# Staging the early V loads through a landing pool, with SBUF budgets and load pacing retuned

A Trainium2 kernel in Tile, reviewed for correctness before it was run.

## The reference

~~~python
import numpy as np
def setup_inputs():
    batch, n_heads, seq_len, head_dim = 4, 8, 1024, 64
    return {
        "q": np.random.randn(batch, n_heads, seq_len, head_dim).astype(np.float32) * 0.1,
        "k": np.random.randn(batch, n_heads, seq_len, head_dim).astype(np.float32) * 0.1,
        "v": np.random.randn(batch, n_heads, seq_len, head_dim).astype(np.float32) * 0.1,
        "bias": np.random.randn(1, 1, seq_len, seq_len).astype(np.float32) * 0.1,
    }
def reference(q: np.ndarray, k: np.ndarray, v: np.ndarray, bias: np.ndarray) -> np.ndarray:
    head_dim = q.shape[-1]
    scale = 1.0 / np.sqrt(head_dim)
    scores = scale * np.matmul(q, k.transpose(0, 1, 3, 2))
    scores = scores + bias
    scores_max = np.max(scores, axis=-1, keepdims=True)
    attn = np.exp(scores - scores_max) / (np.sum(np.exp(scores - scores_max), axis=-1, keepdims=True) + 1e-8)
    return np.matmul(attn, v).astype(np.float32)
import numpy as _np_drawn
_drawn = setup_inputs
def setup_inputs():
    _np_drawn.random.seed(101306910)
    return _drawn()
~~~

## The kernel before

This version passed the check below.

~~~python
from contextlib import ExitStack
import concourse.bass as bass
import concourse.tile as tile
from concourse import mybir
from concourse.masks import make_identity
from concourse._compat import with_exitstack
F32 = mybir.dt.float32
BF = mybir.dt.bfloat16
ACTF = mybir.ActivationFunctionType
ALU = mybir.AluOpType
I32, U32, I16, U16 = mybir.dt.int32, mybir.dt.uint32, mybir.dt.int16, mybir.dt.uint16
@with_exitstack
def kernel_body(
    ctx: ExitStack,
    tc: tile.TileContext,
    q: bass.AP,
    k: bass.AP,
    v: bass.AP,
    bias: bass.AP,
    out: bass.AP,
):
    nc = tc.nc
    B, H, S, D = q.shape
    P = 128
    NCH = S // P
    D1 = D + 1
    NP = B * H // 2
    scale = 1.0 / (D ** 0.5)
    qf = q.rearrange("b (g t) (p c) d -> (b g) p t (c d)", t=2, p=P)
    kf = k.rearrange("b (g t) (p c) d -> (b g) p t (c d)", t=2, p=P)
    vf = v.rearrange("b (g t) (p c) d -> (b g) p t c d", t=2, p=P)
    of = out.rearrange("b h (p c) d -> p (b h) c d", p=P)
    bf_ = bias.rearrange("a b (p c) k -> p (a b c) k", p=P)
    GROUPS = (7, 9)
    SPLIT, EARLY = 2, 7
    RING = 9
    LANDS = 5
    NE = 15
    C0 = 3
    SIDE, SIDES = 3, 1
    consts = ctx.enter_context(tc.tile_pool(name="consts", bufs=1))
    land = ctx.enter_context(tc.tile_pool(name="land", bufs=LANDS))
    side = ctx.enter_context(tc.tile_pool(name="side", bufs=SIDES))
    kq = ctx.enter_context(tc.tile_pool(name="kq", bufs=RING))
    ep = ctx.enter_context(tc.tile_pool(name="ep", bufs=NE))
    op = ctx.enter_context(tc.tile_pool(name="op", bufs=5))
    dp = ctx.enter_context(tc.tile_pool(name="dp", bufs=2))
    dy = ctx.enter_context(tc.tile_pool(name="dy", bufs=3))
    de = ctx.enter_context(tc.tile_pool(name="de", bufs=2))
    small = ctx.enter_context(tc.tile_pool(name="small", bufs=4))
    ps_s = ctx.enter_context(tc.tile_pool(name="ps_s", bufs=1, space=bass.MemoryType.PSUM))
    ps_x = ctx.enter_context(tc.tile_pool(name="ps_x", bufs=1, space=bass.MemoryType.PSUM))
    ident = consts.tile([P, P], BF)
    ident8 = consts.tile([P, P], BF)
    warm = consts.tile([P, 1], F32)
    tick = consts.tile([1, 1], BF)
    sgn = consts.tile([P, 1], F32)
    olast = consts.tile([P, 1, D], F32)
    qs = consts.tile([P, NCH, P], BF)
    qz = [consts.tile([P, NCH, P], BF, name=f"qz{x}") for x in range(2)]
    zeros = ep.tile([P, NCH, P], BF, name="E")[:, :4].rearrange("p c q -> p (c q)")
    braw = consts.tile([P, NCH, S], BF)
    VR = 24
    vall = consts.tile([P, VR, NCH, D1], BF)
    b0f = dp.tile([P, S], F32, name="df")
    q0f = dy.tile([P, S], I32, name="dy").bitcast(F32)[:, :2 * C0 * D].rearrange("p (t c d) -> p t c d", t=2, d=D)
    k0f = dp.tile([P, S], F32, name="df").rearrange("p (t c d) -> p t c d", t=2, d=D)
    places = [ps_s.tile([P, 2, 512], F32, name=f"pl{x}") for x in range(3)]
    slots = []
    round_of = []
    first_pair, split_pair, group_of = set(), set(), {}
    pr0 = 0
    for g, n in enumerate(GROUPS):
        heads = list(range(2 * pr0, 2 * (pr0 + n)))
        rounds = []
        a = (len(heads) * 2 // 3 + 1) // 2 * 2
        tail = [(2, c, h, h == heads[a]) for c in (3, 4) for h in heads[a:]]
        assert len(tail) <= a
        middle = [[(0, 3, h, h == heads[0]), (1, 4, h, h == heads[0])] + tail[i:i + 1] for i, h in enumerate(heads[:a])]
        ends = [[[(x, c + x, h, h == heads[0] and (go or g == 0)) for x in range(3)] for h in heads]
                for go, c in enumerate((5, 0) if g % 2 else (0, 5))]
        rounds = ends[0] + middle + ends[1]
        first_pair.add(pr0)
        group_of[pr0] = g
        split_pair.add(heads[a] // 2)
        for r in rounds:
            round_of += [len(slots)] * len(r)
            slots += r
        pr0 += n
    NS = len(slots)
    assert sorted(x[1:3] for x in slots) == sorted((c, h) for c in range(NCH) for h in range(2 * NP))
    first_slot = {}
    last_slot = {}
    for s, x in enumerate(slots):
        first_slot.setdefault(x[2] // 2, s)
        last_slot[x[2] // 2] = s
    before = {}
    at_place = {}
    for s, x in enumerate(slots):
        before[s] = at_place.get(x[0])
        at_place[x[0]] = s
    dslots = set()
    PLAN = (49, 52, 56, 71, 87, 97, 107, 120, 137, 149, 157, 160, 171, 176, 187, 194, 208, 216, 226, 230,
            240)
    raws, lands, arrs = {}, {}, {}
    BESIDE = (0, 1)
    def beside(pr, x):
        raws[pr, x, 0] = t = land.tile([P, 2, NCH, D], BF, name="qk"[x] + "16").rearrange(
            "p t c d -> p (t c d)").rearrange("p (c t d) -> p c t d", t=2, d=D)
        for y in range(2):
            nc.gpsimd.dma_start(out=t[:, :, y, :], in_=(qf, kf)[x][pr][:, y].rearrange("p (c d) -> p c d", d=D))
        return t[:1, NCH - 1, 1, D - 1:]
    def load_k(pr):
        if pr >= EARLY and 1 in BESIDE:
            return beside(pr, 1)
        lands[pr, 1, 0] = t = land.tile([P, 2, NCH, D], BF, name="k16")
        nc.gpsimd.dma_start(out=t.rearrange("p t c d -> p t (c d)"), in_=kf[pr])
        return t[:1, 1, NCH - 1, D - 1:]
    def load_q(pr, cs):
        if pr >= EARLY and 0 in BESIDE:
            return beside(pr, 0)
        t = consts.tile([P, 2, NCH - C0, D], BF, name=f"qrest{pr}") if cs.start else land.tile([P, 2, NCH, D], BF, name="q16")
        lands[pr, 0, cs.start] = t
        to = t[:, :, :cs.stop - cs.start, :]
        nc.gpsimd.dma_start(out=to.rearrange("p t c d -> p t (c d)"),
                            in_=qf[pr][:, :, cs.start * D:cs.stop * D])
        return to[:1, 1, cs.stop - cs.start - 1, D - 1:]
    def load_b(c):
        nc.gpsimd.dma_start(out=braw[:, c, :], in_=bf_[:, c, :])
        return braw[:1, c, S - 1:]
    def load_v(pr):
        for t in range(2):
            nc.gpsimd.dma_start(out=vall[:, (2 * pr + t) % VR, :, :D], in_=vf[pr][:, t])
        return vall[:1, (2 * pr + 1) % VR, NCH - 1, D - 1:D]
    def arrays(pr):
        if pr not in arrs:
            t = {x: kq.tile([P, NCH, P], BF, name=x) for x in (("ko", "ke", "qo", "qe") if pr else ("ko", "qo"))}
            if pr in split_pair:
                t["qs"] = qs
            if pr in first_pair:
                t["qz"] = qz[group_of[pr] % 2]
            arrs[pr] = t
        return arrs[pr]
    def linked(pr):
        return pr + 1 < NP
    def transposes(pr, which, c0, n, tag, px=None):
        if px is None:
            px = ps_x.tile([P, n, P], BF, tag=tag, name="px")
        for c in range(n):
            if (pr, which, c0) in raws:
                nc.tensor.transpose(px[:, c, :], raws[pr, which, c0][:, c].rearrange("p t d -> p (t d)"), ident[:])
                continue
            for t in range(2):
                nc.tensor.transpose(px[t * D:(t + 1) * D, c, :], lands[pr, which, c0][:, t, c, :], ident[:],
                                    tile_position=(0, t * D))
        return px
    def copy_out(pr, which, c0, n, px):
        t = arrays(pr)
        cs = slice(c0, c0 + n)
        if which:
            nc.vector.tensor_copy(t["ko"][:, cs, :], px[:])
        else:
            nc.vector.tensor_scalar(t["qo"][:, cs, :], px[:], sgn[:], None, op0=ALU.mult)
    def double(pr, which, c0, n, part, w):
        t = arrays(pr)
        cs = slice(c0, c0 + n)
        rows = slice(D, P) if part == 1 else slice(0, D)
        to = arrays(pr + 1) if part == 1 else t
        if which:
            w.tensor_copy(to["ke"][rows, cs, :], t["ko"][rows, cs, :])
        else:
            w.tensor_scalar(to[("qe", "qe", "qs", "qz")[part]][rows, cs, :], t["qo"][rows, cs, :], -1.0, 1.0,
                            op0=ALU.mult, op1=ALU.mult)
    def set_beside(pr, which):
        t = side.tile([P, NCH, 2, D], BF, name="side")
        nc.vector.tensor_copy(t.rearrange("p c t d -> p t c d"), lands[pr, which, 0][:])
        raws[pr, which, 0] = t
    def negate(pr):
        t = raws[pr, 0, 0].rearrange("p t c d -> p (t c d)").rearrange("p (c x) -> p c x", x=P)
        nc.vector.tensor_scalar(t, arrs[pr]["qo"][:], -1.0, 1.0, op0=ALU.mult, op1=ALU.mult)
        return t
    def parts(pr, which):
        return ([0] if pr else []) + ([1] if linked(pr) else []) + (
            [] if which else [2] * (pr in split_pair) + [3] * (pr in first_pair))
    def operands(s):
        x, c, h, start = slots[s]
        pr = h // 2
        t = arrs[pr]
        if start:
            return t["ko"], t["qz"] if pr in first_pair else t["qs"]
        return (t["ko"], t["qo"]) if h % 2 else (t["ke"], t["qe"])
    def fill_half(s, b, what):
        x, c, h, start = slots[s]
        kk, qq = operands(s)
        for i in range(4):
            kc = 4 * b + i
            to = places[x][:, b, i * P:(i + 1) * P]
            if what == "b":
                nc.tensor.matmul(to, braw[:, c, :].rearrange("p (kp kc) -> p kc kp", kc=NCH)[:, kc, :], ident8[:],
                                 start=i == 0, stop=False, skip_group_check=True)
            else:
                nc.tensor.matmul(to, kk[:, kc, :], qq[:, c, :], start=False, stop=True, skip_group_check=True)
    def fill(s):
        for what in "bs" if slots[s][3] and s > 1 else "s":
            for b in range(2):
                fill_half(s, b, what)
    etile = {}
    def exp(s, i=0, n=2):
        if i == 0:
            etile[s] = ep.tile([P, NCH, P], BF, name="E")
        e = etile[s].rearrange("p (b c) q -> p b (c q)", b=2)
        nc.scalar.activation(e[:, i:i + n].rearrange("p b x -> p (b x)"),
                             places[slots[s][0]][:, i:i + n].rearrange("p b x -> p (b x)"), ACTF.Exp, scale=scale)
    LOG2E = 1.4426950408889634
    N = NCH * P
    GU, GP, GQ = 0.8694881564, 6.765011344, -6.638109413
    def d_steps(s):
        t = {}
        w = nc.vector
        def fixed():
            t["y"] = dy.tile([P, N], I32, name="dy")
            t["lo"] = t["y"].bitcast(U16).rearrange("p (q w) -> p q w", w=2)[:, :, 0]
            w.tensor_scalar(t["y"][:], places[slots[s][0]].rearrange("p b x -> p (b x)"), scale * LOG2E * 65536.0,
                            127.0 * 65536.0, op0=ALU.mult, op1=ALU.add)
        def frac():
            t["f"] = dp.tile([P, N], F32, name="df")
            w.tensor_scalar(t["f"][:], t["lo"], GU / 65536.0, None, op0=ALU.mult)
        def inner():
            w.scalar_tensor_tensor(t["f"][:], t["f"][:], GP, t["f"][:], op0=ALU.add, op1=ALU.mult)
        def outer():
            w.scalar_tensor_tensor(t["f"][:], t["f"][:], GQ, t["f"][:], op0=ALU.add, op1=ALU.mult)
        def last():
            etile[s] = de.tile([P, NCH, P], BF, name="de")
            w.scalar_tensor_tensor(etile[s].bitcast(U16).rearrange("p c q -> p (c q)"), t["y"][:], 1.0 / 512.0, t["f"][:],
                                   op0=ALU.mult, op1=ALU.add)
        return [(1140, fixed), (655, frac), (1135, inner), (1135, outer), (1135, last)]
    bank = {}
    def av(group, b, tag):
        if b not in bank:
            bank[b] = [ps_x.tile([P, 7, D1], F32, tag=tag, name="po"), []]
        po, units = bank[b]
        j = len(units)
        units += group
        for kc in range(NCH):
            for i, s in enumerate(group):
                nc.tensor.matmul(po[:, j + i, :], etile[s][:, kc, :], vall[:, slots[s][2] % VR, kc, :],
                                 start=j + i + kc == 0, stop=kc == NCH - 1, skip_group_check=True)
    def joined(units):
        out, left = [], list(range(len(units)))
        while left:
            best = left[:1]
            for j in left[1:]:
                run, dj = [left[0], j], j - left[0]
                dc, dh = (units[j][i] - units[left[0]][i] for i in range(2))
                if min(dc, dh) < 0 or dc and dh:
                    continue
                while run[-1] + dj in left and units[run[-1] + dj] == (units[run[-1]][0] + dc, units[run[-1]][1] + dh):
                    run.append(run[-1] + dj)
                best = max(best, run, key=len)
            left = [j for j in left if j not in best]
            (c, h), (c1, h1) = units[best[0]], units[best[-1]]
            k = len(best) - 1
            to = of[:, h, c:c1 + 1:max(1, (c1 - c) // max(1, k)), :] if h == h1 else of[:, h:h1 + 1:(h1 - h) // k, c, :]
            out.append((to, slice(best[0], best[-1] + 1, best[1] - best[0] if k else 1)))
        return out
    def evac(b):
        po, units = bank[b]
        n = len(units)
        rs = small.tile([P, 7, 1], F32, name="rs")
        nc.vector.reciprocal(rs[:, :n, :], po[:, :n, D:D1])
        ob = olast if n == 1 else op.tile([P, 7, D], F32, name="ob")
        nc.vector.tensor_tensor(ob[:, :n, :], po[:, :n, :D], rs[:, :n, :].to_broadcast([P, n, D]), op=ALU.mult)
        return [(to, ob[:, js]) for to, js in joined([slots[u][1:3] for u in units])]
    with tc.manual_schedule():
        half = NCH // 2
        nc.sync.dma_start(out=q0f[:], in_=qf[0][:, :, :C0 * D].rearrange("p t (c d) -> p t c d", d=D))
        nc.scalar.dma_start(out=b0f[:], in_=bf_[:, 0, :])
        for i in range(2):
            nc.sync.dma_start(out=k0f[:, :, i * half:(i + 1) * half].rearrange("p t c d -> p t (c d)"),
                              in_=kf[0][:, :, i * half * D:(i + 1) * half * D])
        nc.vector.memset(zeros, 0.0)
        nc.vector.memset(warm[:], 0.0)
        nc.vector.memset(sgn[:D, :], -1.0)
        nc.vector.memset(sgn[D:, :], 1.0)
        nc.scalar.activation(warm[:], warm[:], ACTF.Exp)
        make_identity(nc, ident[:])
        nc.gpsimd.memset(qz[0][D:, :, :], 0.0)
        nc.gpsimd.memset(qs[D:, :, :], 0.0)
        for c in (1, 2):
            load_b(c)
        load_k(1)
        load_q(1, slice(0, C0))
        load_k(2)
        load_q(2, slice(0, NCH))
        load_v(0)
        for i in range(10):
            nc.tensor.matmul(places[2][:, 0, :], zeros[:, :P], zeros, start=True, stop=True)
        cast = [de.tile([P, NCH, P], BF, name="de").rearrange("p c (t d) -> p c t d", d=D) for i in range(2)]
        qr0 = raws[0, 0, 0] = cast[0][:, half:half + C0]
        kr0 = [x[:, :half] for x in cast]
        raws[0, 1, 0], raws[0, 1, half] = kr0
        t0 = arrays(0)
        nc.vector.memset(vall[:, :, :, D:D1], 1.0)
        nc.vector.memset(qz[1][D:, :, :], 0.0)
        nc.vector.tensor_scalar(ident8[:], ident[:], 1.0 / scale, None, op0=ALU.mult)
        nc.vector.tensor_copy(qr0.rearrange("p c t d -> p t c d"), q0f[:])
        nc.vector.tensor_copy(kr0[0].rearrange("p c t d -> p t c d"), k0f[:, :, :half])
        nc.scalar.copy(braw[:, 0, :], b0f[:])
        nc.scalar.copy(kr0[1].rearrange("p c t d -> p t c d"), k0f[:, :, half:])
        pq = transposes(0, 0, 0, C0, "xa")
        pk = transposes(0, 1, 0, half, "xb")
        pk2 = places[2].bitcast(BF)[:, 1, :half * P].rearrange("p (c x) -> p c x", x=P)
        nc.vector.tensor_scalar(t0["qz"][:D, :C0, :], pq[:D], 1.0, None, op0=ALU.mult)
        copy_out(0, 1, 0, half, pk)
        for i in range(2):
            fill_half(0, i, "b")
        transposes(0, 1, half, half, None, px=pk2)
        copy_out(0, 1, half, half, pk2)
        copy_out(0, 0, 0, C0, pq)
        fill_half(0, 0, "s")
        exp(0, 0, 1)
        for i in range(2):
            fill_half(1, i, "b")
        fill_half(0, 1, "s")
        exp(0, 1, 1)
        double(0, 1, 0, NCH, 1, nc.vector)
        double(0, 0, 0, C0, 1, nc.vector)
        FILL, BIAS, AV = 452, 530, 264
        L_PE, L_FILL, L_ACT, L_DVE = 195, 256, 265, 140
        EXP = 904
        ISSUE, COPY = 420, 7000
        T0 = 8600.0
        bias_at = {0: T0, 1: T0, 2: 9600}
        raw_at = {(1, 1, 0): 10800, (1, 0, 0): 11500, (2, 1, 0): 12700, (2, 0, 0): 14300}
        v_at, vland_at = {}, {0: 16300}
        t_dma = 15500
        DUE = (72, 95, 137, 98, 82, 97, 108, 84, 144)
        t_pe, t_act, t_dve, t_pool = 9050.0, 9740.0, 9600.0, 9000
        filled, used = {0: T0}, {0: 9740 + L_ACT}
        av_done = {}
        e_at = {0: used[0]}
        x_free = {"xa": T0, "xb": T0}
        ready = {("ko", 0): T0, ("qo", 0, 0): T0, ("qz", 0, 0): T0, ("qe1", 1, 0): T0 + 800, ("ke1", 1): T0 + 800}
        q_items = [(1, 0, 0, C0)] + [(p, 0, 0, NCH) for p in range(2, EARLY)] + [(p, 0, C0, NCH - C0) for p in range(SPLIT)]
        q_items += [(p, 0, 0, NCH) for p in range(EARLY, NP)]
        k_items = [(p, 1, 0, NCH) for p in range(1, NP)]
        n1 = EARLY - 1
        pieces = [y for x in zip(k_items[:n1], q_items[:n1]) for y in x] + q_items[n1:n1 + SPLIT]
        pieces += [y for x in zip(k_items[n1:], q_items[n1 + SPLIT:]) for y in x]
        due = {p: d for p, d in zip(range(EARLY, NP), DUE)}
        need_at = {}
        for p, which, c0, n in pieces:
            need_at[p, which, c0] = min(s for s, x in enumerate(slots) if x[2] // 2 == p and (c0 == 0 or x[1] >= c0))
            need_at[p, which, c0] = min(need_at[p, which, c0] - 4 * (0 < c0), due.get(p, NS))
        queue = {x: [s for s, y in enumerate(slots) if y[0] == x] for x in range(3)}
        queue[0].pop(0)
        next_fill, next_act = 1, 1
        avq = list(range(NS))
        acts = [0]
        dav = []
        dve_q = []
        b_tag, closed = [], []
        TR, SWITCH = 56, 190
        LATE, QCOST = 2, 4400
        flight = []
        LAG, AVG = 7, 247
        LATE_LOADS = {"v5": 36000, "q0": 36700, "v6": 39000, "q1": 39800, "b3": 42000, "b4": 43900,
                      "b5": 45800, "b6": 48300, "b7": 49900}
        DEEP = {True: 4, False: 5}
        E1, E2 = 1450, 1050
        free_lands, loads, loads_v = set(), list(range(EARLY, NP)), []
        sp_q, t_sp = [], T0
        AHEAD, SLACK = 90, 300
        LATER = 1500
        DEP = 115
        MARGIN = 160
        VSLACK = 800
        WINDOW, GRACE = 4, 16
        side_q = [x[:3] for x in pieces if SIDE <= x[0] < EARLY and x[2] == 0]
        side_open, side_at = [], {}
        def part(pr, c):
            return C0 if pr < SPLIT and c >= C0 else 0
        def keys(s):
            x, c, h, start = slots[s]
            pr = h // 2
            if start:
                return [("ko", pr), ("qz" if pr in first_pair else "qs", pr, part(pr, c))]
            if h % 2:
                return [("ko", pr), ("qo", pr, part(pr, c))]
            return [("ke", pr), ("ke1", pr), ("qe", pr, part(pr, c)), ("qe1", pr, part(pr - 1, c))]
        def freed(pr, t):
            free_lands.add(pr)
            while loads and loads[0] - LANDS in free_lands:
                load(loads.pop(0), t)
        def issue(at, cost, depth, load, pr, *a):
            nonlocal t_dma
            if 0 < depth <= len(flight):
                what, t = flight[-depth]
                nc.gpsimd.tensor_copy(tick[:], what)
                at = max(at, t + 100)
            at = pool(at, 1450 if load is load_v or load is load_q and pr >= EARLY else 750)
            t_dma = max(t_dma + cost, at + 2200 + cost)
            flight.append((load(pr, *a), t_dma + 200))
            return t_dma + 200
        def load(pr, t):
            raw_at[pr, 1, 0] = issue(t, 1600, LATE, load_k, pr) + LATER
            raw_at[pr, 0, 0] = issue(t, QCOST, LATE, load_q, pr, slice(0, NCH)) + LATER
            for p in [pr - 1] * (pr > EARLY) + [pr] * (pr + 1 == NP):
                loads_v.append(p)
            next_v(t)
        def next_v(t):
            while loads_v and not any(x[2] // 2 == loads_v[0] - VR // 2 and y not in av_done for y, x in enumerate(slots)):
                p = loads_v.pop(0)
                vland_at[p] = issue(t, 1600, LATE + (p > 12), load_v, p) + 2000
                move_v(p)
        def move_v(pr):
            v_at[pr] = vland_at[pr] + VSLACK * (pr >= EARLY) + 300
        def early(kind, pr):
            nonlocal t_dma
            late = kind + str(pr) in LATE_LOADS
            depth = DEEP[late]
            if kind == "k":
                raw_at[pr, 1, 0] = issue(0, E1, depth, load_k, pr) + SLACK
            elif kind == "q":
                cs = slice(0 if pr >= SPLIT else C0, NCH)
                raw_at[pr, 0, cs.start] = issue(0, E1 if pr >= SPLIT else E2, depth, load_q, pr, cs) + SLACK
                if late:
                    raw_at[pr, 0, cs.start] = LATE_LOADS["q%d" % pr]
            elif kind == "v":
                vland_at[pr] = issue(0, E1, depth, load_v, pr)
                if late:
                    vland_at[pr] = LATE_LOADS["v%d" % pr]
                move_v(pr)
            else:
                issue(0, E1, depth, load_b, pr)
                bias_at[pr] = LATE_LOADS["b%d" % pr]
            if late:
                t_dma = LATE_LOADS[kind + str(pr)] - 200
                flight[-1] = flight[-1][0], t_dma + 200
        def doubles(pr, which, c0, n, t2, urgent):
            if not which and pr >= EARLY:
                def run(t3):
                    to = negate(pr)
                    last = parts(pr, 0)[-1]
                    for x in parts(pr, 0):
                        key = (("qe", "qe1", "qs", "qz")[x], pr + (x == 1), 0)
                        sp_q.append((t3 + 360 + L_DVE, lambda t4, x=x, key=key: copy(pr, x, key[0][:2], to, key, t4, x == last)))
                dve_q.append((t2, 0.2 if urgent else 2, 360, run))
                return
            for x in parts(pr, which):
                key = (("ke", "ke1")[x], pr + (x == 1)) if which else (("qe", "qe1", "qs", "qz")[x], pr + (x == 1), c0)
                if which and (pr >= EARLY or x == 1 and pr >= 2):
                    sp_q.append((t2 + L_DVE, lambda t3, x=x, key=key: copy(pr, x, "ke", arrs[pr]["ko"], key, t3)))
                elif which or urgent:
                    cost = (130 if which else 240) + 38 * n
                    def run(t3, x=x, key=key, cost=cost):
                        double(pr, which, c0, n, x, nc.vector)
                        ready[key] = t3 + cost + L_DVE
                    dve_q.append((t2, (0.2, 0.4, 0.4, 0.2)[x] if urgent else 2, cost, run))
                else:
                    double(pr, which, c0, n, x, nc.gpsimd)
                    pool(t2)
                    ready[key] = pool(0, 125 * n + 100) + 300
        def copy(pr, x, name, source, key, t, last=False):
            rows = slice(D, P) if x == 1 else slice(0, D)
            nc.sync.dma_start(out=arrays(pr + (x == 1))[name][rows], in_=source[rows])
            ready[key] = t + (COPY if t_dma > t + 500 else 3500)
            if last:
                freed(pr, ready[key])
        def get(key):
            return ready.get(key)
        def act_free(s=None):
            t = t_act
            for j in range(next_act, len(acts)):
                t = max(t, filled[acts[j]]) + EXP
                if acts[j] == s:
                    break
            return t
        def fill_ready(s):
            p = before[s]
            t = 0.0
            if p is not None:
                if p in used:
                    t = used[p]
                elif p in filled and p not in dslots:
                    t = act_free(p) + L_ACT
                else:
                    return None
            for key in keys(s):
                if get(key) is None:
                    return None
                t = max(t, get(key))
            if slots[s][3]:
                if slots[s][1] not in bias_at:
                    return None
                t = max(t, bias_at[slots[s][1]])
            return t
        def sided(pr, which, c0):
            return SIDE <= pr < EARLY and c0 == 0
        def next_side():
            if side_q and len(side_open) < SIDES and side_q[0] in raw_at:
                pr, which, c0 = side_q.pop(0)
                side_open.append((pr, which, c0))
                def run(t2):
                    set_beside(pr, which)
                    side_at[pr, which, c0] = t2 + 480 + L_DVE
                dve_q.append((raw_at[pr, which, c0], 0.3, 480, run))
                next_side()
        def pe_cands():
            out = []
            for x in range(3):
                if not queue[x] or queue[x][0] > next_fill + WINDOW:
                    continue
                s = queue[x][0]
                r = fill_ready(s)
                if r is not None and (before[s] is None or before[s] in used):
                    cost = FILL + BIAS * bool(slots[s][3] and s > 1)
                    def do(t, s=s, x=x, cost=cost):
                        nonlocal next_fill
                        fill(s)
                        filled[s] = t + cost + L_FILL
                        queue[x].pop(0)
                        next_fill = min([y[0] for y in queue.values() if y], default=NS)
                        if s in PLAN:
                            dslots.add(s)
                            avq.remove(s)
                            start_d(s)
                        else:
                            acts.append(s)
                    out.append((max(t_pe, r), cost, do, 0, s))
            todo = []
            if avq:
                group = [s for s in avq[:1] if round_of[s] == round_of[avq[0]]]
                have = [s for s in group if s in e_at]
                lag = len([s for s in avq[:NE] if s in e_at])
                if len(have) < len(group):
                    group = have if lag >= 7 and have[:1] == avq[:1] else []
                if avq[0] >= NS - 3:
                    group = [s for s in avq[:1] if s in e_at]
                if group and all(slots[s][2] // 2 in v_at for s in group):
                    todo.append((max(max(e_at[s], v_at[slots[s][2] // 2]) for s in group), group))
            if dav:
                todo.append((dav[0][0], [dav[0][1]]))
            if todo:
                r, group = min(todo)
                b = len(closed)
                if b_tag:
                    tag = b_tag[0]
                    group = group[:7 - len(bank[b][1])]
                else:
                    f, tag = min((x_free[y], y) for y in x_free)
                    r = max(r, f)
                cost = AVG * len(group) if len(group) > 1 else AV
                if r < 1e11:
                    def do(t, group=group, b=b, tag=tag, cost=cost):
                        b_tag[:] = [tag]
                        x_free[tag] = 1e12
                        av(group, b, tag)
                        for s in group:
                            if s in dslots:
                                dav.pop(0)
                            else:
                                avq.remove(s)
                            av_done[s] = t + cost
                        next_v(t)
                        n = len(bank[b][1])
                        z = group[-1]
                        if (n == 7 or n == 6 and not (dav and dav[0][0] < t + cost + 600) or len(av_done) == NS
                                or z >= NS - 2 or z >= NS - 10 and round_of[z] != round_of[z + 1]):
                            closed.append(b)
                            b_tag.clear()
                            close(b, tag, t + cost + L_PE)
                    out.append((max(t_pe, r), cost, do, 1, 0))
            if pieces:
                pr, which, c0, n = pieces[0]
                need = need_at[pr, which, c0]
                ring = pr + linked(pr) - RING
                lag = len([s for s in avq[:NE] if s in e_at])
                raw = (side_at if sided(pr, which, c0) else raw_at).get((pr, which, c0))
                if (raw is not None and next_fill >= need - AHEAD and (ring < 0 or last_slot[ring] < next_fill)
                        and (lag < 7 or need - next_fill < 6)):
                    f, tag = min((x_free[y], y) for y in x_free)
                    r = max(f, raw)
                    cost = n * TR + SWITCH * (which not in BESIDE if pr >= EARLY else not sided(pr, which, c0))
                    urgent = need - next_fill < 20
                    if r < 1e11:
                        def do(t, pr=pr, which=which, c0=c0, n=n, tag=tag, cost=cost):
                            x_free[tag] = 1e12
                            pieces.pop(0)
                            px = transposes(pr, which, c0, n, tag)
                            if sided(pr, which, c0):
                                side_open.remove((pr, which, c0))
                                next_side()
                            if pr < EARLY and which == 0 and c0 == 0:
                                freed(pr, t)
                            def run(t2):
                                copy_out(pr, which, c0, n, px)
                                done = t2 + 60 * n + (180 if which else 300)
                                x_free[tag] = done + L_DVE
                                if which:
                                    ready["ko", pr] = done + L_DVE
                                else:
                                    ready["qo", pr, c0] = done + L_DVE
                                doubles(pr, which, c0, n, done, urgent)
                            dve_q.append((t + cost + L_PE, 0 if urgent else 2, 60 * n + (180 if which else 300), run))
                        out.append((max(t_pe, r), cost, do, 2 if next_fill < need - 12 else 0.5, 0))
            return out
        def pool(at, cost=0):
            nonlocal t_pool
            t_pool = max(t_pool, at) + cost
            return t_pool
        def close(b, tag, t):
            units = bank[b][1]
            cost = 230 + 80 + 65 * len(units)
            last = len(av_done) >= NS - 1
            def run(t2):
                stores = evac(b)
                for i, (to, of_) in enumerate(stores):
                    end = last and i == len(stores) - 1
                    w = nc.scalar if end else nc.sync
                    sp_q.append((t2 + cost + L_DVE, lambda t3, to=to, of_=of_, w=w: w.dma_start(out=to, in_=of_), end))
                x_free[tag] = t2 + cost + L_DVE
            dve_q.append((t, 1, cost, run))
        chains, d_wait, open_d = [], [], set()
        def start_d(s):
            steps = d_steps(s)
            def first(t):
                open_d.add(s)
                steps[0][1]()
                used[s] = t + steps[0][0] + L_ACT + 30
                d_wait.append((t + steps[0][0] + DEP, s, steps))
                next_chain(t)
            dve_q.append((filled[s], 0.5, steps[0][0], first))
        def next_chain(t):
            if d_wait and len(chains) < 2:
                r, s, steps = d_wait.pop(0)
                chains.append(steps[1:])
                step(s, chains[-1], max(r, t))
        def step(s, left, t):
            cost = left[0][0]
            def run(t2):
                left.pop(0)[1]()
                if left:
                    step(s, left, t2 + cost + DEP)
                    return
                dav.append((t2 + cost + L_DVE, s))
                dav.sort()
                open_d.discard(s)
                chains[:] = [x for x in chains if x is not left]
                next_chain(t2 + cost)
            dve_q.append((t, 3 if len(left) > 1 else 4, cost, run))
        def pe_pick():
            c = pe_cands()
            if not c:
                return None
            if done_pe in TURNS:
                c.sort(key=lambda x: (x[0], x[3], x[4]))
                return c[TURNS[done_pe] % len(c)]
            fills = [x for x in c if x[3] == 0]
            others = [x for x in c if x[3] != 0]
            if others and NE <= next_act < len(acts) and acts[next_act - NE] not in av_done:
                return min(others, key=lambda x: (x[3] != 1, x[0]))
            now = [x for x in fills if x[0] <= t_pe]
            if now:
                short = len([s for s in avq[:NE] if s in e_at]) > NE - 3
                due = [x for x in others if x[3] in ((0.5, 1) if short else (0.5,)) and x[0] <= t_pe]
                if due and act_free() - FILL - L_FILL - MARGIN > t_pe + due[0][1]:
                    return due[0]
                return min(now, key=lambda x: x[4])
            limit = 1e12
            r = [y for y in (fill_ready(z[0]) for z in queue.values() if z and z[0] <= next_fill + WINDOW) if y is not None]
            if r:
                limit = max(min(r), act_free() - FILL - L_FILL - MARGIN)
            ok = [x for x in others if x[0] + x[1] <= limit + GRACE]
            return min(ok + fills, key=lambda x: (x[0], x[3])) if ok + fills else None
        def dve_pick():
            can = [x for x in dve_q if (x[1] < 4 or len(dav) < 2) and (x[1] != 0.5 or len(open_d) < 3)]
            if not can:
                return None
            if done_dve in D_TURNS:
                can.sort(key=lambda x: (max(x[0], t_dve), x[1]))
                return can[D_TURNS[done_dve] % len(can)]
            best = min(can, key=lambda x: (max(x[0], t_dve), x[1]))
            start = max(best[0], t_dve)
            if best[1] >= 3:
                soon = [x for x in can if x[1] < 3 and x[0] < start + 350]
                if soon:
                    best = min(soon, key=lambda x: (x[0], x[1]))
            return best
        done_pe, done_dve = 0, 0
        TURNS = {53: 1, 88: 1, 89: 0, 96: 1, 97: 3, 109: 0, 131: 0, 153: 3, 155: 3, 160: 0, 167: 1, 168: 2,
                 170: 0, 176: 1, 241: 2, 246: 0, 250: 0, 251: 0, 256: 0, 257: 1, 261: 1, 276: 3, 292: 1, 312:
                 0, 313: 0, 320: 0, 339: 2, 341: 1, 354: 3, 375: 3, 377: 3, 422: 3, 467: 2, 475: 0, 483: 1}
        D_TURNS = {9: 1, 36: 1, 65: 0, 68: 0, 72: 1, 74: 1, 95: 1, 96: 0, 114: 1, 121: 0, 123: 1, 126: 1,
                   131: 1, 163: 1, 166: 1, 176: 1, 187: 2, 190: 1, 191: 1}
        move_v(0)
        for x in ("k3", "q3", "v1", "k4", "q4", "v2", "k5", "q5", "v3", "k6", "q6", "v4") + tuple(LATE_LOADS):
            early(x[0], int(x[1]))
        next_side()
        while next_fill < NS or next_act < len(acts) or avq or dav or dve_q or sp_q:
            c = []
            if next_act < len(acts):
                s = min(x for x in acts[next_act:] if filled[x] <= max(t_act, filled[acts[next_act]]))
                acts.remove(s)
                acts.insert(next_act, s)
                if next_act < NE or acts[next_act - NE] in av_done:
                    r = max(t_act, filled[s], av_done[acts[next_act - NE]] if next_act >= NE else 0)
                    c.append((r, 0))
            d = dve_pick()
            if d:
                c.append((max(t_dve, d[0]), 1))
            p = pe_pick()
            if p:
                c.append((p[0], 2))
            stores = [x for x in sp_q if len(x) == 2 or not x[2] or next_act == len(acts)]
            if stores:
                o = min(stores, key=lambda x: x[0])
                c.append((max(t_sp, o[0]), 3))
            if not c:
                p = min(pe_cands(), key=lambda x: x[0])
                c.append((p[0], 2))
            t, who = min(c)
            if who == 0:
                s = acts[next_act]
                exp(s)
                t_act = t + EXP
                next_act += 1
                used[s] = e_at[s] = t_act + L_ACT
            elif who == 1:
                dve_q.remove(d)
                t_dve = t + d[2]
                done_dve += 1
                d[3](t)
            elif who == 3:
                sp_q.remove(o)
                t_sp = t + ISSUE
                o[1](t)
            else:
                t_pe = t + p[1]
                done_pe += 1
                p[2](t)
_INS = ['q', 'k', 'v', 'bias']
_OUTS = [((4, 8, 1024, 64), 'float32')]
def kernel(**inputs):
    import numpy as _np
    import concourse.bacc as _bacc
    import concourse.tile as _tile
    from concourse import mybir as _mybir
    from concourse.bass_utils import run_bass_kernel_spmd as _run
    nc = _bacc.Bacc("TRN2", target_bir_lowering=False, num_devices=1)
    arrays, args = {}, []
    for name in _INS:
        a = _np.ascontiguousarray(inputs[name])
        if a.dtype.kind in "iu":
            a = a.astype(_np.int64)
        arrays[f"in_{name}_dram"] = a
        args.append(nc.dram_tensor(f"in_{name}_dram", a.shape, _mybir.dt.from_np(a.dtype), kind="ExternalInput").ap())
    for i, (shape, dtype) in enumerate(_OUTS):
        dt = _mybir.dt.from_np(_np.dtype(dtype))
        args.append(nc.dram_tensor(f"out_{i}_dram", shape, dt, kind="ExternalOutput").ap())
    with _tile.TileContext(nc) as tc:
        kernel_body(tc, *args)
    r = _run(nc, [arrays], core_ids=[0])
    got = tuple(r.results[0][f"out_{i}_dram"] for i in range(len(_OUTS)))
    return got[0]
~~~

## The change

V for the first seven head pairs is now cast-loaded by one contiguous DMA into a three-slot landing pool, and VectorE copies it into the 65-wide `vall` rows. Later pairs still load straight into `vall`. The space comes from two exp tiles and one output tile. The late K, Q and V loads get a deeper in-flight window and uniform modelled costs, and the ones column of `vall` is set earlier.

~~~diff
--- before.py
+++ after.py
@@ -34,17 +34,19 @@
     GROUPS = (7, 9)
     SPLIT, EARLY = 2, 7
     RING = 9
     LANDS = 5
-    NE = 15
+    NE = 13
+    VL = 3
     C0 = 3
     SIDE, SIDES = 3, 1
     consts = ctx.enter_context(tc.tile_pool(name="consts", bufs=1))
     land = ctx.enter_context(tc.tile_pool(name="land", bufs=LANDS))
     side = ctx.enter_context(tc.tile_pool(name="side", bufs=SIDES))
+    vland = ctx.enter_context(tc.tile_pool(name="vland", bufs=VL))
     kq = ctx.enter_context(tc.tile_pool(name="kq", bufs=RING))
     ep = ctx.enter_context(tc.tile_pool(name="ep", bufs=NE))
-    op = ctx.enter_context(tc.tile_pool(name="op", bufs=5))
+    op = ctx.enter_context(tc.tile_pool(name="op", bufs=4))
     dp = ctx.enter_context(tc.tile_pool(name="dp", bufs=2))
     dy = ctx.enter_context(tc.tile_pool(name="dy", bufs=3))
     de = ctx.enter_context(tc.tile_pool(name="de", bufs=2))
     small = ctx.enter_context(tc.tile_pool(name="small", bufs=4))
@@ -102,9 +104,9 @@
     dslots = set()
     PLAN = (49, 52, 56, 71, 87, 97, 107, 120, 137, 149, 157, 160, 171, 176, 187, 194, 208, 216, 226, 230,
             240)
     raws, lands, arrs = {}, {}, {}
-    BESIDE = (0, 1)
+    BESIDE, INPLACE = (0, 1), 7
     def beside(pr, x):
         raws[pr, x, 0] = t = land.tile([P, 2, NCH, D], BF, name="qk"[x] + "16").rearrange(
             "p t c d -> p (t c d)").rearrange("p (c t d) -> p c t d", t=2, d=D)
         for y in range(2):
@@ -128,11 +130,16 @@
     def load_b(c):
         nc.gpsimd.dma_start(out=braw[:, c, :], in_=bf_[:, c, :])
         return braw[:1, c, S - 1:]
     def load_v(pr):
-        for t in range(2):
-            nc.gpsimd.dma_start(out=vall[:, (2 * pr + t) % VR, :, :D], in_=vf[pr][:, t])
-        return vall[:1, (2 * pr + 1) % VR, NCH - 1, D - 1:D]
+        if pr >= INPLACE:
+            for t in range(2):
+                nc.gpsimd.dma_start(out=vall[:, (2 * pr + t) % VR, :, :D], in_=vf[pr][:, t])
+            return vall[:1, (2 * pr + 1) % VR, NCH - 1, D - 1:D]
+        lands[pr, "v"] = vland.tile([P, 2, NCH, D], BF, name="v16")
+        nc.gpsimd.dma_start(out=lands[pr, "v"].rearrange("p t c d -> p t (c d)"),
+                            in_=vf[pr].rearrange("p t c d -> p t (c d)"))
+        return lands[pr, "v"][:1, 1, NCH - 1, D - 1:]
     def arrays(pr):
         if pr not in arrs:
             t = {x: kq.tile([P, NCH, P], BF, name=x) for x in (("ko", "ke", "qo", "qe") if pr else ("ko", "qo"))}
             if pr in split_pair:
@@ -281,8 +288,9 @@
         nc.vector.memset(zeros, 0.0)
         nc.vector.memset(warm[:], 0.0)
         nc.vector.memset(sgn[:D, :], -1.0)
         nc.vector.memset(sgn[D:, :], 1.0)
+        nc.vector.memset(vall[:, :, :, D:D1], 1.0)
         nc.scalar.activation(warm[:], warm[:], ACTF.Exp)
         make_identity(nc, ident[:])
         nc.gpsimd.memset(qz[0][D:, :, :], 0.0)
         nc.gpsimd.memset(qs[D:, :, :], 0.0)
@@ -299,9 +307,8 @@
         qr0 = raws[0, 0, 0] = cast[0][:, half:half + C0]
         kr0 = [x[:, :half] for x in cast]
         raws[0, 1, 0], raws[0, 1, half] = kr0
         t0 = arrays(0)
-        nc.vector.memset(vall[:, :, :, D:D1], 1.0)
         nc.vector.memset(qz[1][D:, :, :], 0.0)
         nc.vector.tensor_scalar(ident8[:], ident[:], 1.0 / scale, None, op0=ALU.mult)
         nc.vector.tensor_copy(qr0.rearrange("p c t d -> p t c d"), q0f[:])
         nc.vector.tensor_copy(kr0[0].rearrange("p c t d -> p t c d"), k0f[:, :, :half])
@@ -360,9 +367,9 @@
         dav = []
         dve_q = []
         b_tag, closed = [], []
         TR, SWITCH = 56, 190
-        LATE, QCOST = 2, 4400
+        LATE, COSTS = 3, {"k": 2300, "q": 2300, "v": 2300}
         flight = []
         LAG, AVG = 7, 247
         LATE_LOADS = {"v5": 36000, "q0": 36700, "v6": 39000, "q1": 39800, "b3": 42000, "b4": 43900,
                       "b5": 45800, "b6": 48300, "b7": 49900}
@@ -370,9 +377,9 @@
         E1, E2 = 1450, 1050
         free_lands, loads, loads_v = set(), list(range(EARLY, NP)), []
         sp_q, t_sp = [], T0
         AHEAD, SLACK = 90, 300
-        LATER = 1500
+        LATER = 1000
         DEP = 115
         MARGIN = 160
         VSLACK = 800
         WINDOW, GRACE = 4, 16
@@ -397,25 +404,35 @@
             if 0 < depth <= len(flight):
                 what, t = flight[-depth]
                 nc.gpsimd.tensor_copy(tick[:], what)
                 at = max(at, t + 100)
-            at = pool(at, 1450 if load is load_v or load is load_q and pr >= EARLY else 750)
+            two = pr >= EARLY and load in [load_q] * (0 in BESIDE) + [load_k] * (1 in BESIDE) or load is load_v and pr >= INPLACE
+            at = pool(at, 1500 if two else 750)
             t_dma = max(t_dma + cost, at + 2200 + cost)
             flight.append((load(pr, *a), t_dma + 200))
             return t_dma + 200
         def load(pr, t):
-            raw_at[pr, 1, 0] = issue(t, 1600, LATE, load_k, pr) + LATER
-            raw_at[pr, 0, 0] = issue(t, QCOST, LATE, load_q, pr, slice(0, NCH)) + LATER
+            raw_at[pr, 1, 0] = issue(t, COSTS["k"], LATE, load_k, pr) + LATER
+            raw_at[pr, 0, 0] = issue(t, COSTS["q"], LATE, load_q, pr, slice(0, NCH)) + LATER
             for p in [pr - 1] * (pr > EARLY) + [pr] * (pr + 1 == NP):
                 loads_v.append(p)
             next_v(t)
         def next_v(t):
             while loads_v and not any(x[2] // 2 == loads_v[0] - VR // 2 and y not in av_done for y, x in enumerate(slots)):
+                if loads_v[0] < INPLACE + VL and loads_v[0] - VL not in v_at:
+                    break
                 p = loads_v.pop(0)
-                vland_at[p] = issue(t, 1600, LATE + (p > 12), load_v, p) + 2000
+                vland_at[p] = issue(t, COSTS["v"], LATE + (p > 12), load_v, p) + LATER
                 move_v(p)
         def move_v(pr):
-            v_at[pr] = vland_at[pr] + VSLACK * (pr >= EARLY) + 300
+            if pr >= INPLACE:
+                v_at[pr] = vland_at[pr] + 300
+                return
+            def run(t2):
+                nc.vector.tensor_copy(vall[:, 2 * pr % VR:2 * pr % VR + 2, :, :D], lands[pr, "v"][:])
+                v_at[pr] = t2 + 430 + L_DVE
+                next_v(v_at[pr])
+            dve_q.append((vland_at[pr] + VSLACK * (pr >= EARLY), 0.3, 430, run))
         def early(kind, pr):
             nonlocal t_dma
             late = kind + str(pr) in LATE_LOADS
             depth = DEEP[late]
~~~

## The check

The check is the build for the chip, then a run in the instruction-level simulator with its race detector on. The run must end, and the outputs must be finite and agree with the reference within bounds. The ways it can end:

A. it passes
B. a data race: two accesses to the same memory (SBUF, PSUM or DRAM) that nothing orders, a PSUM bank conflict among them
C. a semaphore race: a wait that different increments can meet, or an increment or clear that is not ordered with a wait and can change what the wait sees
D. deadlock or hang: instructions wait on each other for ever, whether the build finds the cycle, the simulator stops, or the run times out
E. NaN or inf turns up in an output or on the way
F. wrong values: finite, but they differ from the reference by more than the check allows
G. a read of memory that was never written or still holds another tile's data, or an access out of bounds
H. the build refuses the kernel: no space, an operand or instruction that the hardware rules do not allow, or a check of the builder such as low-precision accumulation
I. the chip stops the program with an error

## The review, before the run

**SBUF space.** Per partition:
- consts: 50912 B
- land: 20480 B
- side: 2048 B
- vland: 3 × 2048 = 6144 B
- kq: 73728 B
- E: 13 × 2048 = 26624 B
- ob: 4 × 1792 = 7168 B
- df, dy, de: 8192 + 12288 + 4096 B
- rs: 128 B

The total is 211808 B, against 211552 B before. The Trainium skill's SBUF page gives about 208 KiB usable (212992 B). It fits, narrowly.

**`v16` slots (least trusted).** `early` emits v1 to v6 before the main loop emits any copy. With v0 that makes seven tiles on three slots. The Pool queue must therefore block: v3 on the copy of v0, v4 on v1, v5 on v2 and v6 on v3. The passing version already did this with six `k16` and six `q16` tiles on five slots, so a slot freed by a later-emitted instruction on another engine is acceptable.

A cycle would need a DVE item ahead of one of these copies to depend on Pool work behind the blocked load.
- Modelled copy times are about 16300, 20050, 24400 and 28750 for v0 to v3. Side copies of k6 and q6 come at about 30500 and 31950.
- Loads k6 and q6 sit behind only v3, which needs only v0's copy.
- Pool work behind v6 is q1's remainder, b3 to b7, any Pool doubles and the loads from pair 7. Bias 3 is first needed at slot 42.
- Exp is gated by `acts[next_act - NE] in av_done`. Slot 18's AV needs v3's copy, so exp cannot reach slot 42 first.
- Pool doubles queue behind `t_pool`, about 42850 after the early loads, well past v3's copy.
- `D_TURNS` reorders by at most two places, too few to put v6's copy ahead of those of v3, v4 and v5.

**Ticks as readers.** With depths 5 and 4, v1, v2 and v3 are read by the ticks before q5, q6 and v5. Each precedes the load that reuses its slot (v4, v5, v6). v0 is not in `flight`.

**AV after the copy.** For staged pairs `v_at[pr]` is set only inside `run`, after `nc.vector.tensor_copy` is emitted. The ordinary AV path tests `in v_at`. The `dav` path does not, so its slots were checked:
- The first PLAN slots are 49 (pair 1), 52 (pair 1) and 56 (pair 5), modelled after 50 µs. v5's copy is at 36 µs.
- Pairs from 7 appear from slot 120, and their loads are emitted long before. Slots 157 and 160 use v14 and v15, emitted with `load(15)`, which follows pair 10's copies before slot 130.

**`next_v` gate.** v7, v8 and v9 wait for v4, v5 and v6 in `v_at`. The copy's `run` sets the entry and then calls `next_v`, so the gate reopens. They are needed only from slot 112.

**E, 13 slots.** `zeros` is tile 0, so act n needs act n−13 released. That is exactly the `NE` guard. The fill window of 4 cannot leave the oldest AV behind 13 newer exps.

**ob, 4 slots.** Stores enter `sp_q` right after each evacuation at 420 ns each. Ordinary banks are several µs apart, and the short final banks closer together, with few stores. A fifth evacuation before the first stores are emitted is implausible; the last single unit uses `olast`.

**Data layout.** Landing `[p, t, c, d]` matches `vf[pr]`, and c and d merge contiguously. The copy fills two rows of `:D`, and the earlier memset fills column `D` for all 24 rows. No unwritten bytes are read.

**Ring reuse of `vall`.** Pairs 12 to 15 overwrite rows of pairs 0 to 3 only after all their slots are in `av_done`.

**Late ticks at depth 3.** They read tiles that are reused only five pairs later. A tick may see a negated Q, which is harmless because its value is discarded.

**PSUM and numerics.** Place and bank guards and the per-place fill order are unchanged. V is still cast once to bf16. `QCOST` has no remaining use, and the `two` expression parses as intended.

Chances: A 88%, B 1%, C 1%, D 5%, E 1%, F 1%, G 1%, H 2%, I 0%.

Forecast: A.

## The result

The version passed the check.

## An earlier try

An earlier version of this change deadlocked:

~~~text
DeadlockException: Deadlock detected!
Tile v16_250 (needed by I-251, InstDMACopy from kernel.py::139) is waiting for a slot of tag 'v16' (without tag= or offset=, a tile's tag is its name) of pool 'vland' (bufs=2); all of that tag's slots are held by v16_241, v16_244.
If the tiles on a line above must be live at the same time, raise bufs= for their tag or give some of them another tag.
  line 778, in kernel: with _tile.TileContext(nc) as tc:
~~~

From that version to this one:

~~~diff
--- before.py
+++ after.py
@@ -36,7 +36,7 @@
     RING = 9
     LANDS = 5
     NE = 13
-    VL = 2
+    VL = 3
     C0 = 3
     SIDE, SIDES = 3, 1
     consts = ctx.enter_context(tc.tile_pool(name="consts", bufs=1))
@@ -45,7 +45,7 @@
     vland = ctx.enter_context(tc.tile_pool(name="vland", bufs=VL))
     kq = ctx.enter_context(tc.tile_pool(name="kq", bufs=RING))
     ep = ctx.enter_context(tc.tile_pool(name="ep", bufs=NE))
-    op = ctx.enter_context(tc.tile_pool(name="op", bufs=5))
+    op = ctx.enter_context(tc.tile_pool(name="op", bufs=4))
     dp = ctx.enter_context(tc.tile_pool(name="dp", bufs=2))
     dy = ctx.enter_context(tc.tile_pool(name="dy", bufs=3))
     de = ctx.enter_context(tc.tile_pool(name="de", bufs=2))
@@ -368,7 +368,7 @@
         dve_q = []
         b_tag, closed = [], []
         TR, SWITCH = 56, 190
-        LATE, COSTS = 2, {"k": 3400, "q": 3400, "v": 3400}
+        LATE, COSTS = 3, {"k": 2300, "q": 2300, "v": 2300}
         flight = []
         LAG, AVG = 7, 247
         LATE_LOADS = {"v5": 36000, "q0": 36700, "v6": 39000, "q1": 39800, "b3": 42000, "b4": 43900,
@@ -378,7 +378,7 @@
         free_lands, loads, loads_v = set(), list(range(EARLY, NP)), []
         sp_q, t_sp = [], T0
         AHEAD, SLACK = 90, 300
-        LATER = 1500
+        LATER = 1000
         DEP = 115
         MARGIN = 160
         VSLACK = 800
~~~

## Why

The pass rests mainly on slot counting in `vland`, and the earlier try with two slots shows which count matters.

**Who reads a `v16` tile.** A staged tile can have two kinds of reader. One is the VectorE copy in `move_v`: `nc.vector.tensor_copy(vall[:, 2 * pr % VR:2 * pr % VR + 2, :, :D], lands[pr, "v"][:])`. The other is a pacing read on Pool, `nc.gpsimd.tensor_copy(tick[:], what)`, where `what` comes from `flight[-depth]`. A slot is given back only after all accessors of its tile. Under `tc.manual_schedule()`, a pacing read queued behind the load that wants the slot therefore closes a cycle on one queue, unless another slot can come free.

**The deadlock with two slots.** The Pool queue in code order is v4, v5, q0, v6, q1. All are paced at this point, so each load creates a tick, a tile and a DMA. From the v4 tile to the v5 tile is 3 numbers. From v5 over q0 to v6 is 6. The report has 241, 244 and 250, with I-251 directly after tile 250. The other neighbouring staged loads in `early` lie 7 or 9 apart, so the holders are v4 and v5 and the waiter is v6.

The late depth is 4 (`DEEP = {True: 4, False: 5}`). Before q1 the list ends in v4, v5, q0, v6, so the tick issued for q1 reads v4. That tick comes after v6's DMA on Pool. With two slots v6 needs v4's or v5's slot; v4's release needs that tick, v5's release needs the tick issued for b3, which reads v5, and both ticks are behind v6. No timing can resolve this.

**Why three slots hold.** The slots rotate v0 to v3, v1 to v4, v2 to v5 and v3 to v6.
- v0 is loaded outside `issue` and has no tick.
- v1 is read by the tick for q5, ahead of v4.
- v2 is read by the tick for q6, ahead of v5.
- v3 is read by the tick for v5, ahead of v6.

The ticks that read v4, v5 and v6 come after v6's load. They do no harm because pair 7 onward takes the path `if pr >= INPLACE:` and no further staged tile is requested. The remaining releases need VectorE copies, and none of those needs Pool work behind the blocked load.

**Space.** By the review's count the kernel takes 211808 B per partition. The third slot costs 2048 B, and reducing `op` from 5 to 4 returns 1792 B. Three slots with `op` at 5 would count to 213600 B, over the 212992 B that the review took from the Trainium skill's SBUF page. That combination was not run.

**AV against the copy.** For staged pairs `v_at[pr]` is set only after the copy is emitted, and ordinary AV work tests `in v_at`. An AV emitted earlier would read rows not yet filled. The `dav` path lacks the test, but its first slots, 49 and 52 for pair 1 and 56 for pair 5, are modelled well after those copies.

**`vall` rows.** The copy writes columns `:D`. The earlier `nc.vector.memset(vall[:, :, :, D:D1], 1.0)` fills the last column of all 24 rows.

**Not settled.** The report names waiter and holders only; the tick as the blocking reader is derived from the code. This version also changed `LATE`, `COSTS`, `LATER` and `op`, so `VL = 3` alone was not run. By the code those four do not touch the order of the early loads. The pass does not show which of them was needed for speed.

## On a chip

No run on a chip is shown, and constants such as `LATE_LOADS` and `COSTS` are the kernel's own time model. The Trainium skill's SBUF page says that VectorE in a 2-port mode locks GpSimd out of writing DMA descriptors. The added V copies, if they run in such a mode, could delay the GpSimd-issued loads; that would cost time, and the ordering derived from the code would not change.

## The review in hindsight

The forecast was right, and the step that decided it is the paragraph on ticks: "With depths 5 and 4, v1, v2 and v3 are read by the ticks before q5, q6 and v5. Each precedes the load that reuses its slot (v4, v5, v6)." It treats a discarded pacing read as a real reader of the tile and compares its place in the queue with the load that wants the slot. The same count with two slots gives the cycle of the earlier try.

The review also put its least trust in the right place, the `v16` slots. Most of that paragraph looks for a path from Pool through VectorE and back, which is the longer cycle; the short one lies on Pool alone.

One sentence more would have completed it. The ticks that read v4, v5 and v6 do fall behind v6's load, and they are harmless here because no staged load follows v6. Raising `INPLACE`, or adding a staged load after v6, would need the count again.

## What to carry to other kernels

When loads rotate through a small pool under `tc.manual_schedule()`, list every reader of each tile, pacing and probe reads included, and check that each one on the load's own queue comes before the load that takes over the slot, and that none on another queue waits for work behind that load. A pacing read that trails by a fixed number of loads can set a lower bound on `bufs`: with two slots the tick on v4 came after v6's load and the build found the deadlock, and the version with three, in which four other settings also changed, passed. Recount when the depth, the load order or the end of the staged range changes.
